# A change to a kernel

A Trainium2 kernel in raw Bass. Each change is traced through the code before it is run; then its result is given, and at the end why.

## The inputs

From the reference program:

~~~python
D_MODEL = 1024
BATCH = 1
SEQ = 256
DEPTH = 2
GRID_W = 64
CTX_LEN = 256
EPS = 1e-6
ROPE_BASE = 10000.0
QBLOCK = 128
N_MOD = 6
MLA_HEADS = 4
MLA_Q_RANK = 256
MLA_KV_RANK = 128
MLA_NOPE = 64
MLA_ROPE = 32
MLA_V = 64
MLA_SCALE = (MLA_NOPE + MLA_ROPE) ** -0.5
SWA_HEADS = 4
SWA_KV_HEADS = 2
SWA_HEAD_DIM = 64
SWA_WINDOW = 128
SWA_SCALE = SWA_HEAD_DIM ** -0.5
DIFF_HEADS = 4
DIFF_QK = 32
DIFF_V = 64
DIFF_SCALE = DIFF_QK ** -0.5
POOL_WINDOWS = (2, 4, 8, 16)
POOL_GROUP = 64
MIX_A = MLA_HEADS * MLA_V
MIX_B = SWA_HEADS * SWA_HEAD_DIM
MIX_C = DIFF_HEADS * DIFF_V
MIX_D = len(POOL_WINDOWS) * POOL_GROUP
D_MIX = MIX_A + MIX_B + MIX_C + MIX_D
IN_SIZES = (MLA_Q_RANK, MLA_KV_RANK, MLA_ROPE,
            SWA_HEADS * SWA_HEAD_DIM, SWA_KV_HEADS * SWA_HEAD_DIM, SWA_KV_HEADS * SWA_HEAD_DIM,
            2 * DIFF_HEADS * DIFF_QK, 2 * DIFF_HEADS * DIFF_QK, DIFF_HEADS * DIFF_V,
            MIX_D)
D_IN = sum(IN_SIZES)
N_EXPERT_GROUPS = 4
D_EXPERT = 512
def setup_inputs(seed: int = 0) -> dict:
    key = jax.random.key(seed)
    ks = jax.random.split(key, 24)
    f32 = jnp.float32
    def nrm(k, shape, scale):
        return jax.random.normal(k, shape, f32) * scale
    return {
        "x": nrm(ks[0], (BATCH, SEQ, D_MODEL), 1.0),
        "c": nrm(ks[1], (BATCH, D_MODEL), 1.0),
        "ctx": nrm(ks[2], (BATCH, CTX_LEN, D_MODEL), 1.0),
        "c_ctx": nrm(ks[3], (D_MODEL,), 1.0),
        "ada_w": nrm(ks[4], (DEPTH, D_MODEL, N_MOD * D_MODEL), 0.5 * D_MODEL ** -0.5),
        "ada_b": nrm(ks[5], (DEPTH, N_MOD * D_MODEL), 0.02),
        "norm_g": 1.0 + nrm(ks[6], (DEPTH, 4, D_MODEL), 0.05),
        "w_in": nrm(ks[7], (DEPTH, D_MODEL, D_IN), D_MODEL ** -0.5),
        "mla_q_gain": 1.0 + nrm(ks[8], (DEPTH, MLA_Q_RANK), 0.05),
        "mla_kv_gain": 1.0 + nrm(ks[9], (DEPTH, MLA_KV_RANK), 0.05),
        "mla_w_uq": nrm(ks[10], (DEPTH, MLA_Q_RANK, MLA_HEADS * (MLA_NOPE + MLA_ROPE)), MLA_Q_RANK ** -0.5),
        "mla_w_ukv": nrm(ks[11], (DEPTH, MLA_KV_RANK, MLA_HEADS * (MLA_NOPE + MLA_V)), MLA_KV_RANK ** -0.5),
        "swa_sink": nrm(ks[12], (DEPTH, SWA_HEADS), 0.5),
        "diff_lambda": nrm(ks[13], (DEPTH, 4, DIFF_QK), 0.1),
        "diff_subln": 1.0 + nrm(ks[14], (DEPTH, DIFF_V), 0.05),
        "pool_w": nrm(ks[15], (DEPTH, len(POOL_WINDOWS), POOL_GROUP, POOL_GROUP), POOL_GROUP ** -0.5),
        "pool_scale": 1.0 + nrm(ks[16], (DEPTH, MIX_D), 0.1),
        "w_out": nrm(ks[17], (DEPTH, D_MIX, D_MODEL), D_MIX ** -0.5),
        "router_gw": nrm(ks[18], (DEPTH, D_MODEL, N_EXPERT_GROUPS), D_MODEL ** -0.5),
        "router_gb": nrm(ks[19], (DEPTH, N_EXPERT_GROUPS), 0.01),
        "router_ew": nrm(ks[20], (DEPTH, D_MODEL, N_EXPERTS), D_MODEL ** -0.5),
        "router_eb": nrm(ks[21], (DEPTH, N_EXPERTS), 0.01),
        "exp_w_gu": nrm(ks[22], (DEPTH, N_EXPERTS, D_MODEL, 2 * D_EXPERT), D_MODEL ** -0.5),
        "exp_w_down": nrm(ks[23], (DEPTH, N_EXPERTS, D_EXPERT, D_MODEL), D_EXPERT ** -0.5),
    }
def setup_inputs(seed=0):
    import zlib
    import numpy as np
    out = dict(_drawn_inputs(seed))
    spreads = {}
    factors = {'mla_kv_gain': 8.0,
     'swa_sink': 64.0,
     'router_gb': 3.499,
     'diff_subln': 5.161,
     'router_eb': 5.585}
    for name, (base, spread) in spreads.items():
        noise = np.random.default_rng([zlib.crc32(name.encode()), seed]).standard_normal(out[name].shape)
        drawn = base * np.exp(spread * noise) if base else spread * noise
        out[name] = jnp.asarray(drawn.astype(out[name].dtype))
    for name, factor in factors.items():
        out[name] = (out[name] * factor).astype(out[name].dtype)
    return out
~~~

## The kernel

This version passes the check below. Parts that the changes do not touch are left out, as marked.

~~~python
import concourse.bass as bass
from concourse import mybir
from contextlib import ExitStack
import numpy as np
F32 = mybir.dt.float32
BF16 = mybir.dt.bfloat16
I32 = mybir.dt.int32
ALU = mybir.AluOpType
ACT = mybir.ActivationFunctionType
AX = mybir.AxisListType
ds = bass.ds
P = 128
D = 1024
KD = D // P
SEQ = 256
NTOK = 512
DEPTH = 2
GRID_W = 64
EPS = 1e-6
HEADS = 4
MLA_NOPE, MLA_ROPE, MLA_V = 64, 32, 64
MLA_QK = MLA_NOPE + MLA_ROPE
MLA_SCALE = MLA_QK ** -0.5
SWA_D, SWA_WINDOW = 64, 128
SWA_SCALE = SWA_D ** -0.5
DIFF_QK = 32
DIFF_SCALE = DIFF_QK ** -0.5
N_EXP, N_GRP, PER_GRP, F_EXP = 16, 4, 4, 512
BLK = 32
MORE = NTOK // BLK - 1
QUADS = P // BLK
MAXBLK = (2 * NTOK + N_EXP * (BLK - 1)) // BLK
COLS = MAXBLK + 3
LAM_INIT = [0.8 - 0.6 * float(np.exp(-0.3 * L)) for L in range(DEPTH)]
NEG = -1e30
LN_EXP = "natural_log_exp_and_others"
C_CQ, C_CKV, C_KR, C_BQ, C_BK, C_BV, C_DQ, C_DK, C_DV, C_U, C_END = (
    0, 256, 384, 416, 672, 800, 928, 1184, 1440, 1696, 1952)
IN_CHUNKS = [(C_CQ, C_BQ), (C_BQ, C_DQ), (C_DQ, C_DV), (C_DV, C_END)]
CST = {}
def constants():
    cols, parts = 0, []
    def put(name, a):
        nonlocal cols
        full = np.zeros((P, a.shape[1]), np.float32)
        full[:a.shape[0]] = a
        CST[name] = (cols, cols + a.shape[1])
        cols += a.shape[1]
        parts.append(full)
# ... lines 50 to 56 left out
    def rope(dim, start, stop):
        rows = SEQ // GRID_W
        row = np.repeat(np.arange(rows), GRID_W).astype(np.float32)
        col = np.tile(np.arange(GRID_W), rows).astype(np.float32)
        n = dim // 4
        inv = (10000.0 ** (-np.arange(n, dtype=np.float32) / n)).astype(np.float32)
        ang = np.concatenate([row[:, None] * inv, col[:, None] * inv], -1)
        c, s = np.ones((P, SEQ), np.float32), np.zeros((P, SEQ), np.float32)
        for b in range(start, stop, dim):
            for i in range(dim):
                c[b + i] = np.cos(ang[:, i % (dim // 2)])
                s[b + i] = np.sin(ang[:, i % (dim // 2)])
        return c, s
# ... lines 70 to 76 stand in the diff
        put("sin_" + name, s)
    t = np.arange(SEQ)
    inv_count = np.zeros((P, 2, SEQ), np.float32)
    for g, w in enumerate((2, 4, 8, 16)):
        cnt = np.minimum(t - w // 2 + w, SEQ) - np.maximum(t - w // 2, 0)
        inv_count[64 * (g % 2):64 * (g % 2) + 64, g // 2] = 1.0 / cnt
    put("inv_count", inv_count.reshape(P, -1))
    put("before", np.triu(np.ones((P, P)), 1) - 1.0)
    q, k = np.arange(P)[:, None], np.arange(SEQ)[None]
    put("band", np.concatenate([np.where(np.abs(k - q - P * i) <= SWA_WINDOW, 0.0, NEG) for i in range(2)], 1))
    put("earlier", np.tile((np.arange(4)[None, :] < np.arange(4)[:, None]).reshape(1, 16), (P, 1)))
    for layer, tiles in ((0, 4), (1, 2)):
        put(f"within{layer}", np.tile(np.arange(16 * tiles) % tiles > 0, (P, 1)))
    put("count", np.tile(np.arange(64), (P, 1)))
    put("quad", np.arange(P)[:, None] // BLK)
# ... lines 92 to 97 stand in the diff
CONSTANTS = constants()
class Marks:
    def __init__(self, nc, ctx, known):
        self.nc, self.ctx, self.known = nc, ctx, known
# ... lines 102 to 106 left out
    def mark(self, family, *keys, by=1):
        self.count[family] = self.count.get(family, 0) + by
        for key in keys:
            assert key not in self.where, key
            self.where[key] = (family, self.count[family])
        return self.sem(family), by
    def name(self, family, key):
        self.where[key] = (family, self.count[family])
    def at(self, *key):
        if self.known is None:
            return self.sem("unknown"), 1
        family, n = self.known.where[key]
        return self.sem(family), n
    def bank(self, *job):
        return (self.known or self).bank_of.get(job, 0)
def hybrid_block(nc, A, out, known=None):
    ctx = ExitStack()
    with ctx:
        M = Marks(nc, ctx, known)
        mark, at, sem = M.mark, M.at, M.sem
        def sb(name, shape, dt=F32):
            return ctx.enter_context(nc.sbuf_tensor(name, shape, dt))
        def scratch(name, shape, dt=F32):
# ... lines 130 to 139 left out
        R1 = sb("R1", [P, 4 * D])
# ... lines 141 to 143 left out
        def part(region, lo, n, s=None, **kw):
            a = region[:, lo:lo + n]
            return a.rearrange(s, **kw) if s else a
# ... lines 147 to 158 left out
        places = {name: [] for name, *_ in attention_places(NTOK)}
        for n in (NTOK, SEQ):
            o = 0
            for name, width, s, kw in attention_places(n):
                if (name, n) == ("dqz", NTOK):
                    places[name].append(part(W[1], 8 * D, width, s, **kw))
                    continue
                places[name].append(part(W[0], o, width, s, **kw))
                o += width
            assert o <= EXP_W
# ... lines 169 to 174 stand in the diff
        h_scaled = [part(R1, i * D, D) for i in range(2)]
        amp2_row, gate1_row = part(R1, 2 * D, D), part(R1, 3 * D, D)
        gate3_row = [part(W[0], s * D, D) for s in range(2)]
        ya = [part(R1 if i < 2 else spare_w, i % 2 * 2 * D, D) for i in range(4)]
        yb = [part(R1 if i < 2 else spare_w, (i % 2 * 2 + 1) * D, D) for i in range(4)]
        lat = sb("lat", [P, 4 * NTOK])
        cq = part(lat, 0, 2 * NTOK, "p (j t) -> p j t", j=2)
        ckv = part(lat, 2 * NTOK, NTOK)
        kr = part(lat, 3 * NTOK, NTOK)
        y_sb = [part(lat, i * 256, 256) for i in range(2)]
# ... lines 185 to 204 left out
        w_uq = sb("w_uq", [P, 2, 384])
# ... lines 206 to 255 left out
        RING, B_SUM, B_ADA = range(6), 6, 7
        def C(name, rows_=P):
            a, b = CST[name]
            return cst[0:rows_, a:b]
        ident = C("ident")
        inv_count = C("inv_count").rearrange("p (j t) -> p j t", j=2)
# ... lines 262 to 265 left out
        def streams_of(n):
            return [(lo, lo + SEQ) for lo in range(0, n, SEQ)]
        def tiles(L):
# ... lines 269 to 275 stand in the diff
        def turned(L, u):
            return probT[u % (2 if units(L)[u][0] == "diff" else 4)]
        def turned_before(L, u):
# ... lines 279 to 282 left out
        def units(L):
            return [(kind, qt, h) for kind in KINDS for qt in range(q_tokens(L) // P) for h in range(HEADS)]
# ... lines 285 to 288 left out
        def rows_at(L):
            return 2 * (len(units(L)) // 3) - 2
        TILES = {"cq0": (0, 0), "cq1": (P, 0), "ckv": (C_CKV, 1), "kr": (C_KR, 1), "bk": (C_BK - C_BQ, 1), "bq0": (0, 0),
# ... lines 292 to 305 stand in the diff
        n_stage0 = len(items)
        stage1 = [(("in", 1, 0), 3), (("in", 1, 1), 4), (("in", 1, 2), 5), (("ada", 1, 4), 1), (("ada", 1, 5), 2),
                  (("ada", 1, 6), 0), (("ada", 1, 7), 2), (("in", 1, 3), 3), (("ada", 1, 8), 0), (("ada", 1, 9), 4),
                  (("ada", 1, 10), 0), (("ada", 1, 11), 4), (("out", 1, 0), 3), (("out", 1, 1), 5)]
        items += [it for it, _ in stage1]
# ... lines 311 to 341 left out
        def _(pe):
# ... lines 343 to 349 left out
            def take(*job, banks=RING):
                bank = min(banks, key=lambda x: taken.get(x, -1))
                reuse(bank, ("read",) + job)
                M.bank_of[job] = bank
                return psum[:, bank, :]
# ... lines 355 to 360 left out
            def ada_item(S, it):
                _, L, i = it
# ... lines 363 to 386 left out
            def project(L):
                S, nq = f"pe_in{L}", q_tokens(L)
                def tile(name, w, t, lo, hi):
                    col, _ = TILES[name]
# ... lines 391 to 407 left out
                for c, names in enumerate((("cq0", "cq1", "ckv", "kr"), ("bk", "bv", "bq0", "bq1"),
# ... lines 409 to 412 left out
                    if c == 0 and L:
                        for name in ("cq0", "cq1"):
                            tile(name, w, take(name, L), 0, SEQ).then_inc(*mark(S, ("filled", name, L)))
                        turn_combined("pe_comb1", L, 1)
                        t = {name: take(name, L) for name in ("ckv", "kr")}
                        for lo in (0, SEQ):
                            for name in ("ckv", "kr"):
                                mm = tile(name, w, t[name], lo, lo + SEQ)
                                if lo:
                                    used = [("used", item_no[it])] if name == "kr" else []
                                    mm.then_inc(*mark(S, ("filled", name, L), *used))
                        continue
                    for name in names:
                        t = take(name, L)
                        if name in VALUES:
                            width, tts = VALUES[name]
                            col = (C_BV - C_BQ) if name == "bv" else 0
# ... lines 430 to 436 left out
                        mm.then_inc(*mark(S, ("filled", name, L), *used))
# ... lines 438 to 450 left out
            def rotate(S, L, name, x, kind, lo, hi):
                pe.wait_ge(*at("tile", L, name))
                t = take("rot", L, name)
                r = C("rot_" + kind)
                nc.tensor.matmul(t[lo:hi, 0:SEQ], r[lo:hi, lo:hi], x, start=True, stop=True)\
                    .then_inc(*mark(S, ("filled", "rot", L, name)))
            def latent_projections(L):
                S, nq = f"pe_lat{L}", q_tokens(L)
                pe.wait_ge(*at("const"))
                for name in ("kr", "bk", "bq0", "bq1"):
                    x, kind, lo, hi = ROPES[L][name]
                    rotate(S, L, name, x, kind, lo, hi)
                if L:
# ... lines 464 to 475 stand in the diff
                    nc.tensor.matmul(t[0:MLA_NOPE, :], w_ukv[:, h * P:h * P + MLA_NOPE], ckv, start=True, stop=True)\
                        .then_inc(*mark(S, ("filled", "ka", L, h)))
                wv = w_ukv[:, :].rearrange("p (h c) -> p h c", h=HEADS)[:, :, MLA_NOPE:P]
                for j in range(2):
                    t = take("va", L, j)
                    for i in range(2):
                        tt = 2 * j + i
# ... lines 483 to 491 stand in the diff
                ring = range(B_ADA if L == 0 else 8)
                def scores(u):
                    kind, qt, h = U[u]
                    nk = NTOK if qt < 2 else SEQ
# ... lines 496 to 502 stand in the diff
                        nc.tensor.matmul(t[:, 0:nk], qas[L][0:MLA_QK, h, qs], kas[L][0:MLA_QK, h, keys], start=True, stop=True)\
                            .then_inc(*mark(S, ("filled", "s", L, u, 0)))
                    elif kind == "swa":
                        if qt == 0 and h == 0:
                            pe.wait_ge(*at("q_zero", L))
                            pe.wait_ge(*at("roped", L, "bq1"))
                        t = take("s", L, u, 0, banks=ring)
                        local = qt < 2
                        if local:
                            nc.tensor.matmul(t[:, 0:SEQ], bqz[L][:, h, qs], bks[L][:, 0:SEQ], start=True, stop=False)
# ... lines 513 to 515 left out
                        mm.then_inc(*mark(S, ("filled", "s", L, u, 0)))
                    else:
                        if qt == 0 and h == 0:
                            pe.wait_ge(*at("dq_split", L, 1))
                            pe.wait_ge(*at("roped", L, "dk1"))
                        j = h // 2
                        for v in range(2):
                            t = take("s", L, u, v, banks=ring)
                            nc.tensor.matmul(t[:, 0:nk], dqs[L][:, j, 2 * (h % 2) + v, qs], dks[L][:, j, keys],
                                             start=True, stop=True).then_inc(*mark(S, ("filled", "s", L, u, v)))
                def turn(u):
# ... lines 527 to 531 left out
                    mm.then_inc(*mark(S, ("filled", "pT", L, u)))
                def pair_values(u):
# ... lines 534 to 546 left out
                    mm.then_inc(*mark(S, ("filled", "o", L, u - 1), ("filled", "o", L, u)))
                def values(u):
# ... lines 549 to 557 left out
                    t = take("o", L, u, banks=spare(ring))
                    for i in range(n):
                        mm = nc.tensor.matmul(t[:, 0:64], turned(L, u)[:, i, :], dvs[L][:, k0 + i, h * 64:h * 64 + 64], start=(i == 0), stop=(i == n - 1))
                    mm.then_inc(*mark(S, ("filled", "o", L, u)))
                per = len(U) // 3
                for i in range(len(U) + AHEAD + 1):
                    if i < len(U):
                        scores(i)
                    if AHEAD <= i < len(U) + AHEAD:
# ... lines 567 to 575 stand in the diff
                        nc.tensor.transpose(t[0:64, 0:P], row_src[:, :], ident).then_inc(*mark(S, ("filled", "rowT", L)))
                        pe.wait_ge(*at("rt_ab", L))
                        t = take("rt_c", L, banks=ring)
                        for k in range(KD):
                            mm = nc.tensor.matmul(t[:, 0:40], ones[:, :], w_rtb[:, k, :, :], start=(k == 0), stop=(k == KD - 1))
                        mm.then_inc(*mark(S, ("filled", "rt_c", L)))
                    if i in merged_at(L):
                        merge_diff(L, merged_at(L)[i], ring)
                    if i == 2 * per + AHEAD + 4:
                        for j in range(2):
                            pe.wait_ge(*at("dg", L, j))
                            t = take("pool", L, j, banks=ring)
                            nc.tensor.matmul(t[:, 0:nq], w_pool[:, j, :], dgs[L][:, j, 0:nq], start=True, stop=True)\
                                .then_inc(*mark(S, ("filled", "pool", L, j)))
# ... lines 590 to 600 left out
            def merge_diff(L, q, banks=range(8)):
                pe.wait_ge(*at("om", L, "diff", q))
# ... lines 603 to 605 left out
                mm.then_inc(*mark(f"pe_mix{L}", ("filled", "mT", L, "diff", q)))
# ... lines 607 to 665 left out
                nc.tensor.matmul(t[:, 0:n], C("before"), chosen[:, 0:n], start=True, stop=False)
# ... lines 667 to 689 left out
                            pe.wait_ge(sem(f"w_{('lo', 'hi')[k // 4]}{place}"), landed)
# ... lines 691 to 731 left out
            def turn_combined(S, L, s):
                for tt in (2 * s, 2 * s + 1):
                    pe.wait_ge(*at("xs", L, tt))
                for kk in range(KD // 2):
# ... lines 736 to 741 left out
                    mm.then_inc(*mark(S, ("filled", "yT", L, s, kk)))
# ... lines 743 to 746 left out
            for k in range(KD):
# ... lines 748 to 750 left out
                mm.then_inc(*mark(S0, ("filled", "x0", k)))
# ... lines 752 to 756 left out
            nc.tensor.transpose(t[:, P:P + 96], bias_rows[0:96, :], ident[0:96, 0:96])\
                .then_inc(*mark(S0 + "_vec", ("filled", "vec")))
# ... lines 759 to 762 left out
            for L in range(DEPTH):
# ... lines 764 to 767 left out
                latent_projections(L)
                mix(L)
                project_out(L)
# ... lines 771 to 777 stand in the diff
            eng.wait_ge(*at("pads"))
            for g in range(4):
                lo = 64 * (g % 2)
                eng.dma_start(w_pool[lo:lo + 64, g // 2, lo:lo + 64], A["pool_w"][L, g])\
                    .then_inc(*mark(S, *([("small_w", L)] if g == 3 else []), by=16))
        def read(eng, *job):
            eng.wait_ge(*at("filled", *job))
            return psum[:, M.bank(*job), :]
        @block.scalar
        def _(act):
# ... lines 788 to 794 left out
            def finish_rstd(S, tag, last, span, width, free, bank=B_SUM):
# ... lines 796 to 802 left out
                a(rstd[:, lo:hi], rstd[:, lo:hi], ACT.Exp, scale=-0.5).then_inc(*mark(S, ("rstd", tag)))
            def norm_stats(L, tt, junk):
# ... lines 805 to 807 left out
                a(rs[:, 28, tt:tt + 1], rs[:, 26, tt:tt + 1], ACT.Ln, scale=1.0 / D, bias=C("eps")).then_inc(*mark(S, ("x_ln", L, tt)))
                act.wait_ge(*at("x_ln", L, tt))
                a(rs[:, 29, tt:tt + 1], rs[:, 28, tt:tt + 1], ACT.Exp, scale=-0.5).then_inc(*mark(S, ("x_rstd", L, tt)))
            def half_stats(S, key, col, tt, src, between=None):
# ... lines 812 to 816 left out
                a(c[1], c[0], ACT.Identity, scale=1.0 / D, bias=C("eps")).then_inc(*mark(S, (key, "part")))
                a(rstd[:, :], src(1), ACT.Square, accum_out=c[2]).then_inc(*mark(S, (key, "sq", 1)))
                act.wait_ge(*at(key, "sq", 1))
                a(c[3], c[2], ACT.Ln, scale=1.0 / D, bias=c[1]).then_inc(*mark(S, (key, "ln")))
                act.wait_ge(*at(key, "ln"))
                a(c[4], c[3], ACT.Exp, scale=-0.5).then_inc(*mark(S, (key, "rstd")))
            def modulate_combined(L, s):
                S = f"act_mod{L}{s}"
                act.wait_ge(*at("amp", L, 0))
                for kk in range(KD // 2):
                    src = read(act, "yT", L, s, kk)
                    for i in range(2):
                        k = 2 * kk + i
                        a(hT[:, k, s * SEQ:(s + 1) * SEQ], src[:, i * SEQ:(i + 1) * SEQ], ACT.Identity,
                          scale=amp[L][:, 0, k, s:s + 1], bias=mod[L][:, k, s:s + 1])\
                            .then_inc(*mark(S, ("h", L, s, k), *([("read", "yT", L, s, kk)] if i else [])))
            def copy(S, dst, job, n=NTOK, lo=0, hi=P, scale=1.0, keys=()):
                src = read(act, *job)[lo:hi, 0:n]
                a(dst, src, ACT.Copy, scale=scale).then_inc(*mark(S, ("read", *job), *keys))
            def project(L):
                S, nq = f"act_in{L}", q_tokens(L)
# ... lines 838 to 841 left out
                for j in range(2):
                    act.wait_ge(*at("read", f"cq{j}", L))
# ... lines 844 to 846 left out
                for g in range(4):
                    keys = [("read", "kr", L), ("tile", L, "kr")] if g == 3 else []
                    a(kr[64:96, g * P:(g + 1) * P], src[MLA_ROPE * g:MLA_ROPE * (g + 1), 0:P], ACT.Copy).then_inc(*mark(S, *keys))
                if L:
                    act.wait_ge(*at("used", item_no[("ada", 1, 4)]))
                copy(S, bks[L], ("bk", L), keys=[("tile", L, "bk")])
                finish_rstd(S, ("cq", L), 1, (0, nq), 256, ("ckvn", L - 1) if L else None)
                square(S, ("ckv", L), 0, ckv, NTOK, 0)
                copy(S, bvs[L][:, :, :].rearrange("p t c -> p (t c)"), ("bv", L), keys=[("v", L, "swa")])
                for j in range(2):
                    src = read(act, f"bq{j}", L)
                    for b in range(2 if nq > SEQ else 0):
                        a(bqz[L][64 * b:64 * b + 64, 2 * b + j, SEQ:nq], src[64 * b:64 * b + 64, SEQ:nq], ACT.Copy, scale=SWA_SCALE)
                    a(bqs[L][:, j, :], src[:, 0:SEQ], ACT.Copy, scale=SWA_SCALE)\
                        .then_inc(*mark(S, ("read", f"bq{j}", L), ("tile", L, f"bq{j}")))
# ... lines 862 to 869 stand in the diff
                         keys=[("v", L, "diff")] if j else [])
                for j in range(2):
                    if L == 0:
# ... lines 873 to 876 left out
                    ns = nq // SEQ
                    a(up[j][:, 0:ns, 16:16 + SEQ], src[:, 0:nq].rearrange("p (s t) -> p s t", s=ns), ACT.Copy)\
                        .then_inc(*mark(S, ("read", f"u{j}", L)))
            def latent_projections(L):
# ... lines 881 to 893 stand in the diff
                per = len(U) // 3
                def softmax(u):
                    kind, qt, h = U[u]
                    nk = NTOK if qt < 2 else SEQ
                    act.wait_ge(*at("nmax", L, u))
                    if u > AHEAD:
                        act.wait_ge(*at("filled", "pT", L, u - AHEAD - 1))
                    if u >= 8:
                        act.wait_ge(*at(*(("read", "o") if U[u - 8][0] == "diff" else ("prob",)), L, u - 8))
# ... lines 903 to 912 left out
                def probs_out(u):
# ... lines 914 to 916 left out
                    if turned_before(L, u) >= 0:
                        act.wait_ge(*at("filled", "o", L, turned_before(L, u)))
# ... lines 919 to 1046 left out
            def rest_of_loads():
                with nc.allow_non_contiguous_dma(reason="small vectors"):
                    _, lo = CST["soon"]
# ... lines 1050 to 1088 left out
        def _(v):
            tt_, ts, stt = nc.vector.tensor_tensor, nc.vector.tensor_scalar, nc.vector.scalar_tensor_tensor
            red = nc.vector.tensor_reduce
            def ada_rows(S, L, r):
# ... lines 1093 to 1096 left out
                if (L, r) != (0, 0):
                    v.wait_ge(*at("filled", "adaT", *((L, r - 1) if r else (L - 1, 2))))
                nc.vector.tensor_copy(ada_sb[:, :], psum[:, B_ADA, :]).then_inc(*mark(S, ("ada_sb", L, r)))
            def ada_fold(S, L, r):
                for k in range(KD):
# ... lines 1102 to 1106 left out
                    if k == 0:
                        ts(ada_acc, w, c, None, ALU.mult).then_inc(*mark(S, ("fold", L, r, k)))
# ... lines 1109 to 1112 left out
            def ada_columns(S, L, r):
                t = read(v, "adaT", L, r).rearrange("p (q g c) -> p q g c", q=4, g=4)
                for q in range(4):
                    dst = mod[L][:, r * 16:(r + 1) * 16, :].rearrange("p (g q) s -> p q g s", q=4)[:, q, :, :]
                    b = ada_bT[:, L * 48 + r * 16:L * 48 + (r + 1) * 16].rearrange("p (g q) -> p q g", q=4)[:, q, :]
                    ins = tt_(dst, t[:, q, :, 0:2], b.unsqueeze(2).to_broadcast([P, 4, 2]), ALU.add)
                ins.then_inc(*mark(S, ("read", "adaT", L, r)))
# ... lines 1120 to 1125 left out
                    tt_(amp[L][:, 1, :, :], mod[L][:, 16:24, :], gains(1), ALU.mult).then_inc(*mark(S, ("amp", L, 1)))
                else:
                    tt_(amp[L][:, 3, :, :], mod[L][:, 40:48, :], gains(3), ALU.mult)
                    stt(amp[L][:, 2, :, :], mod[L][:, 32:40, :], 1.0, gains(2), ALU.add, ALU.mult).then_inc(*mark(S, ("amp", L, 2)))
            roped = []
            def rope(S, L, name):
                x, kind, lo, hi = ROPES[L][name]
                i = len(roped) % 2
                roped.append((L, name))
                t = read(v, "rot", L, name)[lo:hi, 0:SEQ]
                tt_(rope_s[i][lo:hi, :], t, C("sin_" + kind)[lo:hi, :], ALU.mult).then_inc(*mark(S, ("read", "rot", L, name)))
                v.wait_ge(*at("read", "rot", L, name))
                v.wait_ge(*at("x_cos", L, name))
                if name[:2] == "bq":
                    for b in range(2):
                        r = slice(64 * b, 64 * b + 64)
                        ins = tt_(bqz[L][r, 2 * b + int(name[2]), 0:SEQ], rope_c[i][r, :], rope_s[i][r, :], ALU.add)
                    ins.then_inc(*mark(S, ("roped", L, name)))
                else:
                    tt_(x, rope_c[i][lo:hi, :], rope_s[i][lo:hi, :], ALU.add).then_inc(*mark(S, ("roped", L, name)))
            def latents(L):
                S, nq = f"v_lat{L}", q_tokens(L)
                v.wait_ge(*at("rstd", ("cq", L)))
                for j in range(2):
                    stt(cq[:, j, 0:nq], cq[:, j, 0:nq], vecT[:, 64 + 2 * L + j:65 + 2 * L + j], rstd[:, 0:nq], ALU.mult, ALU.mult)\
# ... lines 1151 to 1153 left out
                if L:
                    ada_rows(S, 1, 1)
                    ada_fold(S, 1, 2)
# ... lines 1157 to 1166 stand in the diff
            def rope_late(S, L, name):
                rope(S, L, name)
                if name[:2] == "dq":
# ... lines 1170 to 1176 stand in the diff
                    ins.then_inc(*mark(S, ("dq_split", L, j)))
            def mix(L):
                S = f"v_mix{L}"
                U, nq = units(L), q_tokens(L)
                per = len(U) // 3
                def maxima(u):
# ... lines 1183 to 1185 left out
                    if u >= 8:
                        v.wait_ge(*at("read", "s", L, u - 8, 1 if U[u - 8][0] == "diff" else 0))
                        if U[u - 8][0] == "swa":
                            v.wait_ge(*at("sink", L, u - 8))
                    for j in range(2 if kind == "diff" else 1):
                        ins = red(s_[:, j:j + 1], read(v, "s", L, u, j)[:, 0:nk], AX.X, ALU.max, negate=True)
                    if kind == "swa":
                        ins.then_inc(*mark(S, ("smax", L, u)))
                        v.wait_ge(*at("smax", L, u))
                        ins = tt_(s_[:, 0:1], s_[:, 0:1], neg_sink[:, L * 4 + h:L * 4 + h + 1], ALU.min)
                    ins.then_inc(*mark(S, ("nmax", L, u)))
                def weigh(u):
# ... lines 1198 to 1200 left out
                    v.wait_ge(*at("read", "s", L, u, 1 if kind == "diff" else 0))
# ... lines 1202 to 1213 left out
                    if kind != "diff":
                        v.wait_ge(*at("rinv", L, u))
                        p = prob[u % (AHEAD + 1)][:, 0:nk]
                        ts(p, p, s_[:, 7:8], None, ALU.mult).then_inc(*mark(S, ("prob", L, u)))
# ... lines 1218 to 1225 left out
                for i in range(len(U) + AHEAD + 2):
# ... lines 1227 to 1236 left out
                        outputs(i - AHEAD - 2)
                    for q in range(tiles(L)):
                        if i == diff_out(L, q):
# ... lines 1240 to 1247 stand in the diff
                    if L == 0 and i - 1 in ADA_TURN:
                        ada_columns(S, *ADA_TURN[i - 1])
                diff_norm(L, tiles(L) - 1)
            def diff_sums(L, q):
                S = f"v_mix{L}"
                if q == 0:
                    v.wait_ge(*at("filled", "o", L, 2 * (len(units(L)) // 3) - 1))
# ... lines 1255 to 1258 left out
                red(dstat[:, q, 0:4], tmp.rearrange("p (h c) -> p h c", h=HEADS), AX.X, ALU.add).then_inc(*mark(S, ("dsum", L, q)))
            def diff_norm(L, q):
# ... lines 1261 to 1263 left out
                tt_(o_, o_, dstat[:, q, 8:12].unsqueeze(2).to_broadcast([P, HEADS, 64]), ALU.mult).then_inc(*mark(S, ("on", L, q)))
                v.wait_ge(*at("on", L, q))
                tt_(o_, o_, subln[:, L, :].unsqueeze(1).to_broadcast([P, HEADS, 64]), ALU.mult).then_inc(*mark(S, ("om", L, "diff", q)))
            def add_out(L):
# ... lines 1268 to 1282 left out
                    nc.vector.tensor_copy(hT[:, 4:8, tt * P:(tt + 1) * P], src).then_inc(*mark(S, ("read", "xt", L, tt, 1), ("xT", L, tt, 1)))
                def scale(tt):
# ... lines 1285 to 1289 left out
                def logits(tt):
                    v.wait_ge(*at("read", "rt_c", L))
                    v.wait_ge(*at(("x2", L, tt), "rstd"))
                    dst = lg[:, 0:20 * n].rearrange("p (g t j) -> p g t j", g=5, t=n)[:, :, tt, :]
# ... lines 1294 to 1305 left out
            def route(L):
# ... lines 1307 to 1357 left out
                for off, src in ((T_NB, nb32[:, 1:17]), (T_START, start32[:, 0:16]), (T_CUM, start32[:, 1:17]), (T_TOTAL, start32[:, 16:17])):
                    ins = ts(tabs[L][:, off:off + src.shape[1]], src, 1.0 / BLK, None, ALU.mult)
# ... lines 1360 to 1410 left out
            def combine(L):
# ... lines 1412 to 1418 left out
                def add_to_x(tt):
# ... lines 1420 to 1423 left out
                    dst = x_tok[:, tt, :] if L == 0 else ya[tt]
# ... lines 1425 to 1437 left out
            def shared_rows():
# ... lines 1439 to 1444 left out
                for L in range(DEPTH):
                    ins = tt_(dlp[:, L, :, :], d[:, L, :, 0, :], d[:, L, :, 1, :], ALU.mult)
# ... lines 1447 to 1450 left out
                for L in range(DEPTH):
                    ins = stt(neg_lam[:, L:L + 1], dlp[:, L, 1, 0:1], -LAM_INIT[L], dlp[:, L, 0, 0:1], ALU.add, ALU.subtract)
# ... lines 1453 to 1456 left out
            ts(c_t[:, :, :], c_t[:, :, :], 1.0, None, ALU.add).then_inc(*mark(S0, ("c1",)))
# ... lines 1458 to 1471 left out
            nc.vector.tensor_copy(ada_bT[:, :], t[:, P:P + 96]).then_inc(*mark(S0, ("read", "vec")))
# ... lines 1473 to 1479 left out
            v.wait_ge(*at("const"))
            nc.vector.tensor_copy(band[:, :], C("band"))
            nc.vector.tensor_copy(ident16[:, :], ident).then_inc(*mark("v_band", ("band",)))
            for L in range(DEPTH):
                if L:
                    v.wait_ge(*at("filled", "yT", 1, 0, KD // 2 - 1))
# ... lines 1486 to 1495 left out
        def _(g_):
            gt = nc.gpsimd.tensor_tensor
            def zero_queries(L):
                g_.wait_ge(*at("filled", "ckv", L))
                if L:
                    g_.wait_ge(*at("used", item_no[("ada", 1, 4)]))
                nc.gpsimd.memset(bqz[L][64:P, 0:2, :], 0.0)
# ... lines 1503 to 1509 stand in the diff
                    if n:
                        g_.wait_ge(*at("x_cos", L, order[n - 1]))
                    if n >= 2:
                        g_.wait_ge(*at("roped", L, order[n - 2]))
                    gt(rope_c[n % 2][lo:hi, :], x, C("cos_" + kind)[lo:hi, :], ALU.mult).then_inc(*mark(S, ("x_cos", L, name)))
            def pooling(L, j):
                S, ns = f"g_pool{L}", q_tokens(L) // SEQ
                n = [0]
                def step(ins, *keys):
                    n[0] += 1
                    ins.then_inc(*mark(S, ("pstep", L, j, n[0]), *keys))
# ... lines 1521 to 1524 left out
                if j == 0:
                    g_.wait_ge(*at("x_cos", L, "dk1"))
# ... lines 1527 to 1538 left out
            def vectors(L):
                S = f"g_vec{L}"
                g_.wait_ge(*at("amp", L, 2))
                if L:
                    g_.wait_ge(*at("filled", "rowT", L - 1))
# ... lines 1544 to 1548 left out
                if L:
                    g_.wait_ge(*at("filled", "lg", L - 1, tiles(L - 1) - 1))
                for s in range(2):
                    gt(w_rta[:, s, :, :], w_rt[:, :, :], amp[L][:, 2, :, s].unsqueeze(2).to_broadcast([P, KD, 20]), ALU.mult)
                    ins = gt(w_rtb[:, :, s, :], w_rt[:, :, :], mod[L][:, 24:32, s].unsqueeze(2).to_broadcast([P, KD, 20]), ALU.mult)
                ins.then_inc(*mark(S, ("rt_ab", L)))
# ... lines 1555 to 1560 left out
            def route(L):
# ... lines 1562 to 1568 left out
                for tt in range(nt):
# ... lines 1570 to 1576 left out
                    dst = h_out.rearrange("p (a k r) -> p k a r", a=QUADS, k=KD)
# ... lines 1578 to 1640 left out
        def _(sp):
            def load(n):
# ... lines 1643 to 1647 left out
                dst = staged(it) if it[0] != "ada" else stage[buf].rearrange("p (k c) -> p k c", k=2)
                sp.dma_start(dst, stage_source(it)).then_inc(*mark(f"dma_stage{buf}", ("staged", n), by=16))
            DONE = {"lo": "lo_done", "hi": "gu_done", "dn": "y_done"}
            def load_piece(L, e, place, piece):
# ... lines 1652 to 1655 left out
                dst = pieces[place][piece].rearrange("p (k n) -> p k n", k=4)
# ... lines 1657 to 1688 left out
                sp.wait_ge(*at("filled", "lg", L, tiles(L) - 1))
# ... lines 1690 to 1712 left out
def kernel(**inputs):
# ... lines 1714 to 1725 left out
    _, counts = build(None)
    nc, _ = build(counts)
    r = _run(nc, [arrays], core_ids=[0])
    return r.results[0]["out_0_dram"]
~~~

## The check

Each version is built for the chip and then run in the instruction-level simulator with its race detector on. The run must end, and the outputs must be finite and agree with the reference within bounds. A version can fail by a data race, a semaphore race, a deadlock, NaN or inf, wrong values, a read of memory that it has not written, or a refusal by the build. The simulator fills memory that was never written with NaN and refuses most reads of bytes that still belong to an earlier tile.

## Change 1, to the kernel above

~~~diff
--- before.py
+++ after.py
@@ -70,7 +70,7 @@
     put("ident", np.eye(P))
     put("eps", np.full((P, 1), EPS))
     CST["soon"] = (0, cols)
-    for name, dim, a, b in (("mla", MLA_ROPE, MLA_NOPE, MLA_QK), ("swa", SWA_D, 0, P), ("diff", DIFF_QK, 0, P)):
+    for name, dim, a, b in (("swa", SWA_D, 0, P), ("diff", DIFF_QK, 0, P)):
         put("rot_" + name, rot(dim, a, b))
         c, s = rope(dim, a, b)
         put("cos_" + name, c)
@@ -92,6 +92,7 @@
     for layer, tiles in ((0, 4), (1, 2)):
         put(f"token{layer}", QUADS * np.tile(np.arange(P)[:, None] + P * np.arange(tiles)[None], (1, 2)))
     put("quarter", np.arange(P)[:, None] // DIFF_QK == np.arange(4)[None])
+    put("quarter_scaled", (np.arange(P)[:, None] // DIFF_QK == np.arange(4)[None]) * DIFF_SCALE)
     CST["loaded"] = (0, cols)
     put("zeros", np.zeros((P, D // 2)))
     return np.concatenate(parts, 1)
@@ -169,6 +170,7 @@
         qas, kas, vas, bks, bqs, bqz, dks, bvs, dvs, dgs, dqs = places.values()
         prob = [part(R1, i * NTOK, NTOK) for i in range(3)] + [part(spare_w, 0, NTOK)]
         prob2 = part(R1, 3 * NTOK, NTOK)
+        qr = part(R1, 2 * NTOK, NTOK)
         rope_c = [part(R1, 6 * NTOK + i * SEQ, SEQ) for i in range(2)]
         rope_s = [part(R1, 7 * NTOK + i * SEQ, SEQ) for i in range(2)]
         ada_acc = part(R1, 0, 2 * D)
@@ -269,7 +271,7 @@
             return q_tokens(L) // P
         K_SOME, K_DIFF = (0, 1, 2, 3, 6, 7), (4, 5)
         AHEAD = 3
-        ROPED_LATE = {3: "dq0", 4: "dk0", 5: "dq1", 6: "dk1"}
+        ROPED_LATE = [{4: "dq0", 8: "dk0", 12: "dq1", 16: "dk1"}, {3: "dq0", 4: "dk0", 5: "dq1", 6: "dk1"}]
         KINDS = ("mla", "swa", "diff")
         def uses(place):
             return len(range(place, N_EXP, 3))
@@ -292,14 +294,12 @@
                  "bq1": (0, 0), "dq0": (0, 0), "dq1": (P, 0), "dk0": (C_DK - C_DQ, 1), "dk1": (C_DK - C_DQ + P, 1),
                  "u0": (C_U - C_DV, 0), "u1": (C_U - C_DV + P, 0)}
         VALUES = {"bv": (P, range(4)), "dv0": (256, range(2)), "dv1": (256, range(2, 4))}
-        ROPES = [{"kr": (kr[64:96, 0:SEQ], "mla", 64, 96), "bk": (bks[L][:, 0:SEQ], "swa", 0, P)} for L in range(DEPTH)]
+        ROPES = [{"kr": (kr[64:96, 0:SEQ], "diff", 64, 96), "qr": (qr[:, 0:SEQ], "diff", 0, P), "bk": (bks[L][:, 0:SEQ], "swa", 0, P)} for L in range(DEPTH)]
         for L in range(DEPTH):
             for j in range(2):
                 ROPES[L][f"bq{j}"] = (bqs[L][:, j, 0:SEQ], "swa", 0, P)
                 ROPES[L][f"dq{j}"] = (dqs[L][:, j, 0, 0:SEQ], "diff", 0, P)
                 ROPES[L][f"dk{j}"] = (dks[L][:, j, 0:SEQ], "diff", 0, P)
-            for i in range(HEADS):
-                ROPES[L][f"qa{i}"] = (qas[L][0:MLA_QK, i, 0:SEQ], "mla", 0, MLA_QK)
         items = [("ada", 0, i) for i in range(4)] + [("in", 0, i) for i in range(3)]
         items += [("ada", 0, 4), ("in", 0, 3)] + [("ada", 0, i) for i in range(5, 12)] + [("ada", 1, i) for i in range(4)]
         items += [("out", 0, i) for i in range(2)]
@@ -464,12 +464,11 @@
                     ada_turn(S, 1, 2)
                 pe.wait_ge(*at("small_w", L))
                 pe.wait_ge(*at("cqn", L))
-                for h in range(HEADS):
-                    t = take("qa", L, h)
+                for col, job in ((2 * P, ("qr", L)), (0, ("qn", L, 0)), (P, ("qn", L, 1))):
+                    t = take(*job)
                     for j in range(2):
-                        mm = nc.tensor.matmul(t[0:MLA_QK, 0:nq], w_uq[:, j, h * MLA_QK:(h + 1) * MLA_QK], cq[:, j, 0:nq],
-                                              start=(j == 0), stop=(j == 1))
-                    mm.then_inc(*mark(S, ("filled", "qa", L, h)))
+                        mm = nc.tensor.matmul(t[:, 0:nq], w_uq[:, j, col:col + P], cq[:, j, 0:nq], start=(j == 0), stop=(j == 1))
+                    mm.then_inc(*mark(S, ("filled", *job)))
                 pe.wait_ge(*at("ckvn", L))
                 for h in range(HEADS):
                     t = take("ka", L, h)
@@ -483,9 +482,8 @@
                         mm = nc.tensor.matmul(t[:, i * 256:(i + 1) * 256], ckv[:, tt * P:(tt + 1) * P], wv,
                                               start=True, stop=True)
                     mm.then_inc(*mark(S, ("filled", "va", L, j)))
-                for name in ("qa0", "qa1", "qa2", "qa3"):
-                    x, kind, lo, hi = ROPES[L][name]
-                    rotate(S, L, name, x, kind, lo, hi)
+                x, kind, lo, hi = ROPES[L]["qr"]
+                rotate(S, L, "qr", x, kind, lo, hi)
             def mix(L):
                 S = f"pe_mix{L}"
                 U, nq = units(L), q_tokens(L)
@@ -496,7 +494,7 @@
                     keys, qs = slice(NTOK - nk, NTOK), slice(qt * P, (qt + 1) * P)
                     if kind == "mla":
                         if qt == 0:
-                            pe.wait_ge(*at("roped", L, f"qa{h}"))
+                            pe.wait_ge(*at("qr_out", L, h))
                             pe.wait_ge(*at("ka", L, h))
                             pe.wait_ge(*at("kr_out", L, h))
                         t = take("s", L, u, 0, banks=ring)
@@ -567,9 +565,9 @@
                         turn(i - AHEAD)
                     if i > AHEAD:
                         values(i - AHEAD - 1)
-                    if i in ROPED_LATE:
-                        x, kind, lo, hi = ROPES[L][ROPED_LATE[i]]
-                        rotate(S, L, ROPED_LATE[i], x, kind, lo, hi)
+                    if i in ROPED_LATE[L]:
+                        x, kind, lo, hi = ROPES[L][ROPED_LATE[L][i]]
+                        rotate(S, L, ROPED_LATE[L][i], x, kind, lo, hi)
                     if i == rows_at(L):
                         pe.wait_ge(*at("row_src", L))
                         t = take("rowT", L, banks=ring)
@@ -771,7 +769,11 @@
                 route(L)
                 experts(L)
         def small_weights(eng, L, S):
-            eng.dma_start(w_uq[:, :, :], A["mla_w_uq"][L].rearrange("(j p) n -> p j n", p=P)).then_inc(*mark(S, by=16))
+            for j in range(2):
+                src = A["mla_w_uq"][L].rearrange("(j p) (h c) -> p j h c", p=P, h=HEADS)[:, j, :, :]
+                for at_col, lo, hi in ((0, 0, MLA_NOPE), (2 * P, MLA_NOPE, MLA_QK)):
+                    dst = w_uq[:, j, at_col:at_col + HEADS * (hi - lo)].rearrange("p (h c) -> p h c", h=HEADS)
+                    eng.dma_start(dst, src[:, :, lo:hi]).then_inc(*mark(S, by=16))
             eng.dma_start(w_ukv[:, :], A["mla_w_ukv"][L]).then_inc(*mark(S, by=16))
             eng.dma_start(w_rt[:, :, 0:4], A["router_gw"][L].rearrange("(k p) n -> p k n", p=P)).then_inc(*mark(S, by=16))
             eng.dma_start(w_rt[:, :, 4:20], A["router_ew"][L].rearrange("(k p) n -> p k n", p=P)).then_inc(*mark(S, by=16))
@@ -862,8 +864,13 @@
                 finish_rstd(S, ("ckv", L), 0, (0, NTOK), 128, ("cqn", L))
                 if L:
                     act.wait_ge(*at("used", item_no[("ada", 1, 7)]))
+                else:
+                    act.wait_ge(*at("const"))
                 for j in range(2):
-                    copy(S, dqs[L][:, j, 0, 0:nq], (f"dq{j}", L), nq, scale=DIFF_SCALE, keys=[("tile", L, f"dq{j}")])
+                    src = read(act, f"dq{j}", L)
+                    for c in range(4 if nq > SEQ else 0):
+                        a(dqs[L][:, j, c, SEQ:nq], src[:, SEQ:nq], ACT.Copy, scale=C("quarter_scaled")[:, c:c + 1])
+                    copy(S, dqs[L][:, j, 0, 0:SEQ], (f"dq{j}", L), SEQ, scale=DIFF_SCALE, keys=[("tile", L, f"dq{j}")])
                     copy(S, dks[L][:, j, :], (f"dk{j}", L), keys=[("tile", L, f"dk{j}")])
                 for j in range(2):
                     copy(S, dvs[L][:, 2 * j:2 * j + 2, :].rearrange("p t c -> p (t c)"), (f"dv{j}", L),
@@ -881,13 +888,24 @@
                 S, nq = f"act_lat{L}", q_tokens(L)
                 if L:
                     act.wait_ge(*at("used", item_no[("ada", 1, 10)]))
-                for h in range(HEADS):
-                    copy(S, qas[L][0:MLA_QK, h, 0:nq], ("qa", L, h), nq, hi=MLA_QK, scale=MLA_SCALE, keys=[("tile", L, f"qa{h}")])
+                src = read(act, "qr", L)
+                for h in range(HEADS if nq > SEQ else 0):
+                    a(qas[L][64:96, h, SEQ:nq], src[MLA_ROPE * h:MLA_ROPE * (h + 1), SEQ:nq], ACT.Copy, scale=MLA_SCALE)
+                a(qr[:, 0:SEQ], src[:, 0:SEQ], ACT.Copy, scale=MLA_SCALE).then_inc(*mark(S, ("read", "qr", L), ("tile", L, "qr")))
+                for j in range(2):
+                    src = read(act, "qn", L, j)
+                    for b in range(2):
+                        keys = [("read", "qn", L, j)] if b else []
+                        a(qas[L][0:MLA_NOPE, 2 * j + b, 0:nq], src[64 * b:64 * b + 64, 0:nq], ACT.Copy, scale=MLA_SCALE).then_inc(*mark(S, *keys))
                 for h in range(HEADS):
                     copy(S, kas[L][0:MLA_NOPE, h, :], ("ka", L, h), hi=MLA_NOPE, keys=[("ka", L, h)])
                 for j in range(2):
                     copy(S, vas[L][:, 2 * j:2 * j + 2, :].rearrange("p t c -> p (t c)"), ("va", L, j),
                          keys=[("v", L, "mla")] if j else [])
+                for name, dst, src in (("kr", kas[L], [kr[64:96, :]] * HEADS), ("qr", qas[L], [qr[MLA_ROPE * h:MLA_ROPE * (h + 1), 0:SEQ] for h in range(HEADS)])):
+                    act.wait_ge(*at("roped", L, name))
+                    for h in range(HEADS):
+                        a(dst[64:96, h, 0:src[h].shape[1]], src[h], ACT.Copy).then_inc(*mark(S, (name + "_out", L, h)))
             def mix(L):
                 S = f"act_mix{L}"
                 U, nq = units(L), q_tokens(L)
@@ -1157,10 +1175,7 @@
                     ada_columns(S, 1, 1)
                     ada_rows(S, 1, 2)
                 rope(S, L, "kr")
-                v.wait_ge(*at("roped", L, "kr"))
-                for h in range(HEADS):
-                    nc.vector.tensor_copy(kas[L][64:96, h, :], kr[64:96, :]).then_inc(*mark(S, ("kr_out", L, h)))
-                for name in ("bk", "bq0", "bq1", "qa0", "qa1", "qa2", "qa3"):
+                for name in ("bk", "bq0", "bq1", "qr"):
                     rope(S, L, name)
                     if L and name == "bq1":
                         ada_columns(S, 1, 2)
@@ -1170,7 +1185,7 @@
                     j, nq = int(name[2]), q_tokens(L)
                     v.wait_ge(*at("roped", L, name))
                     for c in (1, 2, 3, 0):
-                        ins = ts(dqs[L][:, j, c, 0:nq], dqs[L][:, j, 0, 0:nq], C("quarter")[:, c:c + 1], None, ALU.mult)
+                        ins = ts(dqs[L][:, j, c, 0:SEQ], dqs[L][:, j, 0, 0:SEQ], C("quarter")[:, c:c + 1], None, ALU.mult)
                         if c == 3:
                             ins.then_inc(*mark(S, ("dq_rest", L, j)))
                             v.wait_ge(*at("dq_rest", L, j))
@@ -1240,8 +1255,8 @@
                             diff_sums(L, q)
                         if i == diff_out(L, q) + 2:
                             diff_norm(L, q)
-                    if i in ROPED_LATE:
-                        rope_late(S, L, ROPED_LATE[i])
+                    if i in ROPED_LATE[L]:
+                        rope_late(S, L, ROPED_LATE[L][i])
                     if L == 0 and ADA_ITEM.get(i - 1, (0, 0))[1] % 4 == 3:
                         la, ia = ADA_ITEM[i - 1]
                         ada_rows(S, la, ia // 4)
@@ -1503,7 +1518,7 @@
                 nc.gpsimd.memset(bqz[L][0:64, 2:4, :], 0.0).then_inc(*mark(f"g_rope{L}", ("q_zero", L)))
             def cosines(L):
                 S = f"g_rope{L}"
-                order = ["kr", "bk", "bq0", "bq1", "qa0", "qa1", "qa2", "qa3", "dq0", "dk0", "dq1", "dk1"]
+                order = ["kr", "bk", "bq0", "bq1", "qr", "dq0", "dk0", "dq1", "dk1"]
                 for n, name in enumerate(order):
                     x, kind, lo, hi = ROPES[L][name]
                     g_.wait_ge(*at("tile", L, name))
~~~

### Trace

1. Hunks in order.
 - Constants: the "mla" rotation, cosine and sine go, and `quarter_scaled` comes in.
 - `qr` is placed at R1 columns 1024 to 1535.
 - `ROPED_LATE` becomes one dictionary per layer.
 - `ROPES` gains "qr", moves "kr" to kind "diff", and loses qa0 to qa3.
 - PE: four `qa` jobs become `qr`, `qn 0` and `qn 1`, and one rotation replaces four.
 - The MLA score wait names `qr_out`, and late rotations are indexed by layer.
 - `small_weights` loads `w_uq` by four DMAs in a new column order.
 - Scalar project: masked writes of `dqs` columns SEQ:nq, and a wait on `const`.
 - Scalar latents: `qr`, `qn`, and new copies marked `kr_out` and `qr_out`.
 - Vector: the `kr_out` copies go, the rope list is shorter, and `dqs` is split over 0:SEQ only.
 - GpSimd: `order` goes from 12 names to 9.

2. Weights. `at_col` 0 takes 4*64 = 256 columns and `at_col` 256 takes 4*32 = 128, so 384 in all, the width of `w_uq`. PE reads cols 256:384 for `qr`, 0:128 for heads 0 and 1, and 128:256 for heads 2 and 3. The `small_w` key sits on the last DMA of the family, so its threshold is the sum of all increments. The Trainium skill's DMA page warns that intermediate values prove nothing, but here the whole total is awaited. Closed.

3. Do the rotation tables for kr still match? "diff" has dim 32 over 0:P, and the block at 64:96 gets the same angles as the old `rope(32, 64, 96)`. `rotate` uses `r[64:96, 64:96]`. In `qr`, head h is at partitions 32h to 32h+31, each one aligned block. Same values.

4. Scalar latents. For L=0, nq=512: columns 256:512 of `qas[0][64:96, h]` come from `src[32h:32h+32]`, and rows 0:64 come from `src[64b:64b+64]` into head 2j+b. For h=3 the source starts at partition 96 with 32 partitions; for b=1 it starts at 64 with 64. `qr_out` fills columns 0:256 of rows 64:96 and `kr_out` fills `kas` rows 64:96 with width 512. PE waits `qr_out`, `ka` and `kr_out` for each head. The `qn` writes precede `qr_out` on the Scalar queue, which the skill calls strict FIFO. Every byte of rows 0:96 has a writer.

5. Does `qr` collide in R1? It is `prob[2]`, first written by `softmax(2)`, which waits `nmax`; Vector marks that after its own wait on Scalar's `read s` of unit 0, which comes after all four `qr_out` reads. Rotation and cosine reads precede `roped qr`, which Scalar awaits. `ada_acc` covers R1 columns 0:2048, which includes `qr`. At L=1 PE runs `ada_turn(S, 1, 2)` before the `qr` matmuls. That turn needs the row copied into `ada_sb`, which in turn needs the sum over `ada_acc` to be complete. Scalar's first `qr` write follows `filled qr`. Closed on the printed lines.

6. `const` wait in Scalar project at L=0: can it hang if the load is issued later on the Scalar queue? Just before it, `finish_rstd(..., ("cqn", L))` takes `cqn` as its gating key, and Vector produces `cqn` in `latents(0)`, after its own `v.wait_ge(*at("const"))`. If that argument is waited on, as its name `free` suggests, the new wait adds no cycle. The body is left out.

7. `dqs`. Scalar writes c = 0..3 over 256:512 with mask times scale, then plain c=0 over 0:256 with the `tile` mark. Vector splits 0:256 in the order 1, 2, 3, 0. PE waits `dq_split(L, 1)`, which follows `roped`, `x_cos` and `tile dq1`, so the masked writes are covered. A per-partition scale is a form the Scalar engine takes. At L=0 c = 1..3 are now written earlier than before, in W[1] at 8*D; other users of that range are left out. At L=1 nq = 256, so no masked writes occur.

8. Late ropes. L=0 has 48 units with diff from 32, and the last rope is at i=16. L=1 has 24 units with diff from 16, and the last is at i=6. PE and Vector use the same dictionary. Vector order is kr, bk, bq0, bq1, qr, dq0, dk0, dq1, dk1, equal to `order`.

9. Does the two-buffer alternation agree between the engines? GpSimd writes `rope_c[n % 2]` with n from `enumerate(order)`, restarting at 0 in each layer. Vector picks `i = len(roped) % 2` from `roped = []`, created once ahead of both layers and never reset in the printed lines. Before the change a layer had 12 names, so Vector's parity at L=1 started at 12 % 2 = 0. Now it has 9.
 - L=0: kr 0/0, bk 1/1, ... dk1 n=8 gives 0, and len 8 gives 0. Agreement throughout.
 - L=1: kr has n=0, so GpSimd writes `rope_c[0][64:96]`. Vector has len 9 and reads `rope_c[1][64:96]`.
 - L=1 bk: GpSimd writes `rope_c[1]`, Vector reads `rope_c[0]`.
 - L=1 dk1: GpSimd 0, len 17 gives 1.

10. Is Vector's L=1 kr read ordered with GpSimd's write of the same buffer? Vector waits `rot kr`, its own `read rot` and `x_cos kr`, then reads `rope_c[1][64:96]`. GpSimd's bk step, n=1, waits `tile bk` and `x_cos kr`, then writes `rope_c[1][0:P]`. The wait on `roped` only applies for n >= 2. So GpSimd does not wait for Vector's kr add, and Vector does not wait for `x_cos bk`. PE's kr rotation needs `tile kr` and a bank, not GpSimd's bk product. Neither direction has an edge. The bytes overlap: R1 columns 3328:3584, partitions 64:96.

11. The next trip repeats it. GpSimd's bq0, n=2, waits `roped kr` and `x_cos bk`, then writes `rope_c[0]`. Vector's bk add waits `x_cos bk` and reads `rope_c[0]`. Nothing orders these two either, since the `roped bk` wait comes only with n=3. The guard of two steps back protects the buffer only when both sides have the same parity.

12. Values would also be wrong at L=1: kr would be summed with stale R1 contents or with bk's product. That comes from the same mismatch and reaches the output only at the end, whereas the unordered pair is met when layer 1 ropes kr. `rope_s` is written and read by Vector under one index, so it is sound.

13. Weighing. Weight columns, `qr` aliasing and the masked queries close on the printed lines. The odd count of 9 against a counter that spans both layers is certain on every schedule, and makes GpSimd and Vector touch the same `rope_c` buffer with no wait between them. The forecast is a data race in layer 1, ahead of any value comparison.

Verdict before the run: it fails with a data race (chance of passing: 3 in 100).

### Result

The version failed with a data race.

~~~text
RaceCondition: Single-core race (core 0)
READ(R1) without proper synchronization with prior op WRITE(R1) which is Pool instruction #164, but this READ is only synchronized with Pool instructions through #163.
Prior Instruction I-8123 :  PL TensorTensor wait:S[g_rope1]>=2 out=[dt.float32@R1_set+3328:[[4096, 128], [1, 256]]] in=[dt.float32@weights0_set+4096:[[12288, 128], [1, 256]], dt.float32@cst_set+257:[[2758, 128], [1, 256]]] op=AluOpType.mult  update:S[g_rope1]++1
Current Instruction I-7264 : DVE TensorTensor wait:S[g_rope1]>=2 out=[dt.float32@lat_set+132608:[[2048, 32], [1, 256]]] in=[dt.float32@R1_set+265472:[[4096, 32], [1, 256]], dt.float32@R1_set+265984:[[4096, 32], [1, 256]]] op=AluOpType.add  update:S[v_lat1]++1
~~~

## Trying a fix

Steps 9 and 10 found it. DVE I-7264, layer 1's kr add, reads R1 offset 265472 = 64*4096+3328, `rope_c[1]`; Pool I-8123 writes bk's product from 3328. Both wait `g_rope1` >= 2. Vector's index must restart per layer, as `enumerate(order)` does.

~~~diff
--- before.py
+++ after.py
@@ -1149,5 +1149,5 @@
             def rope(S, L, name):
                 x, kind, lo, hi = ROPES[L][name]
-                i = len(roped) % 2
+                i = sum(layer == L for layer, _ in roped) % 2
                 roped.append((L, name))
                 t = read(v, "rot", L, name)[lo:hi, 0:SEQ]
~~~

Counting only the current layer's entries gives kr index 0 in both layers, so Vector reads the buffer that GpSimd filled and the wait on `roped` two steps back guards it again. Layer 0 keeps its indices. Layer 1 reuses `rope_c[0]` after layer 0's dk1, with a whole layer between. The remaining risk is a fault later in layer 1, such as the reuse of `qr`'s columns through left-out lines; the printed waits speak against one. Chance of passing: 89 in 100.

The patched version passed the check.

The run confirms that the restarted index clears the reported race and that the whole change then passes. It proves no single hunk alone, and the patched version was not run on a chip. The patch cures the fault: Vector now reads the buffer whose product it awaited, with no wait added, and no overlap or part of the change is given up. The printed `cosines` is another place to mend: a GpSimd count that runs on over both layers would also agree with Vector's old index (not run).

## Why change 1 failed

A read must be synchronized with the prior write to its bytes; the message states this rule. Before the change, an even count per layer brought both engines into layer 1 on the same buffer.

A chip would be harmed too: the Trainium skill's overview calls unsynced access by parallel engines a real hazard, and even in a lucky order the sum for kr would take its cosine term from the wrong buffer (not run).

The trace in hindsight. The forecast was right; steps 9 and 10 decided it and hold. Step 6 rested on the left-out body of `finish_rstd`, step 5 partly on left-out `ada_turn` and fold lines, and step 7 left other users of W[1] open. Step 5 thus said too much in calling `qr` closed on the printed lines, and so did step 13 in saying it of `qr` and the masked queries. The patched version keeps those parts and passed, which settles those doubts for the simulator. The second pair in step 11 and the wrong sums in step 12 share the cause. The patch removes both, and neither was reported by a run.

To carry over. When a change alters how many items a layer passes through a two-slot buffer, compare how each engine computes its slot index, and check that both give the same slot for every item. They do if both restart at the same point or both run on; if only one restarts, the count per layer must be even.
